# A change to a kernel

A Trainium2 kernel in raw Bass. Each change is traced through the code before it is run; then its result is given, and at the end why.

## The inputs

From the reference program:

~~~python
D_MODEL = 1024
BATCH = 1
SEQ = 512
DEPTH = 2
CHUNK = 64
Q_BLOCK = 128
N_MIXERS = 2
N_CONV_LAYERS = (DEPTH + 1) // 2
N_ATTN_LAYERS = DEPTH // 2
CONV_WIDTH = 31
N_HEADS = 8
HEAD_DIM = D_MODEL // N_HEADS // 2
V_DIM = 2 * HEAD_DIM
N_GROUPS = 4
EXPERTS_PER_GROUP = 8
N_EXPERTS = N_GROUPS * EXPERTS_PER_GROUP
TOP_K = 2
D_EXPERT = D_MODEL // 2
ROW_BLOCK = 256
EPS = 1e-6
kernel_name = "hybrid_conv_diffattn_hmoe"
_drawn_inputs = setup_inputs
def setup_inputs(seed: int = 0) -> dict:
    key = jax.random.key(seed)
    ks = iter(jax.random.split(key, 32))
    f32 = jnp.float32
    def nrm(shape, scale):
        return jax.random.normal(next(ks), shape, f32) * scale
    def gain(shape):
        return 1.0 + nrm(shape, 0.02)
    D, NC, NA = D_MODEL, N_CONV_LAYERS, N_ATTN_LAYERS
    return {
        "x": nrm((BATCH, SEQ, D), 1.0),
        "norm1_g": gain((DEPTH, D)),
        "norm2_g": gain((DEPTH, D)),
        "conv_w_in": nrm((NC, D, 2 * D), D ** -0.5),
        "conv_b_in": nrm((NC, 2 * D), 0.02),
        "conv_dw": nrm((NC, CONV_WIDTH, D), CONV_WIDTH ** -0.5),
        "conv_dw_b": nrm((NC, D), 0.02),
        "conv_ln_g": gain((NC, D)),
        "conv_ln_b": nrm((NC, D), 0.02),
        "conv_w_out": nrm((NC, D, D), D ** -0.5),
        "conv_b_out": nrm((NC, D), 0.02),
        "attn_w_qkv": nrm((NA, D, 3 * D), D ** -0.5),
        "attn_q_g": gain((NA, HEAD_DIM)),
        "attn_k_g": gain((NA, HEAD_DIM)),
        "attn_lq1": nrm((NA, HEAD_DIM), 0.1),
        "attn_lk1": nrm((NA, HEAD_DIM), 0.1),
        "attn_lq2": nrm((NA, HEAD_DIM), 0.1),
        "attn_lk2": nrm((NA, HEAD_DIM), 0.1),
        "attn_subln_g": gain((NA, V_DIM)),
        "attn_w_o": nrm((NA, D, D), D ** -0.5),
        "moe_w_grp": nrm((DEPTH, D, N_GROUPS), D ** -0.5),
        "moe_b_grp": nrm((DEPTH, N_GROUPS), 0.01),
        "moe_w_exp": nrm((DEPTH, D, N_EXPERTS), D ** -0.5),
        "moe_b_exp": nrm((DEPTH, N_EXPERTS), 0.01),
        "moe_w1": nrm((DEPTH, N_EXPERTS, D, D_EXPERT), D ** -0.5),
        "moe_w3": nrm((DEPTH, N_EXPERTS, D, D_EXPERT), D ** -0.5),
        "moe_w2": nrm((DEPTH, N_EXPERTS, D_EXPERT, D), D_EXPERT ** -0.5),
    }
def setup_inputs(seed=0):
    import zlib
    import numpy as np
    out = dict(_drawn_inputs(seed))
    spreads = {}
    factors = {'attn_q_g': 4.045,
     'attn_k_g': 3.078,
     'attn_lq1': 5.234,
     'attn_subln_g': 2.832,
     'moe_b_grp': 8.0,
     'moe_b_exp': 3.95}
    for name, (base, spread) in spreads.items():
        noise = np.random.default_rng([zlib.crc32(name.encode()), seed]).standard_normal(out[name].shape)
        drawn = base * np.exp(spread * noise) if base else spread * noise
        out[name] = __import__('jax').numpy.asarray(drawn.astype(out[name].dtype))
    for name, factor in factors.items():
        out[name] = (out[name] * factor).astype(out[name].dtype)
    return out
~~~

## The kernel

This version passes the check below. Parts that the changes do not touch are left out, as marked.

~~~python
import math
from contextlib import ExitStack
import concourse.bass as bass
from concourse import mybir
F32 = mybir.dt.float32
F16 = mybir.dt.float16
BF16 = mybir.dt.bfloat16
I32 = mybir.dt.int32
ALU = mybir.AluOpType
ACT = mybir.ActivationFunctionType
AX = mybir.AxisListType
P = 128
D = 1024
T = 512
NT = T // P
NC = D // P
EPS = 1e-6
# ... lines 18 to 23 stand in the diff
GROUPS = 4
PER_GROUP = 8
EXPERTS = GROUPS * PER_GROUP
D_EXPERT = 512
ROUTES = GROUPS + EXPERTS
SLOTS = 64
ASSIGN = 2 * T
OVER = (ASSIGN - 1) // (SLOTS + 1)
TILES = EXPERTS + OVER
STEPS = T // SLOTS - 1
RING = 6
UNIT = 4096
# ... lines 36 to 38 left out
MIX_UNITS = (6, 8)
MOE_UNITS = 3 * EXPERTS - 4
FIRST = (0, MIX_UNITS[0] + MOE_UNITS)
ROUTE_LOADS = 16 * (12 + 4 * LAYERS)
LAMBDA_INIT = 0.8 - 0.6 * math.exp(-0.3 * 1)
def trunk(nc, x, norm1_g, norm2_g, conv_w_in, conv_b_in, conv_dw, conv_dw_b, conv_ln_g, conv_ln_b,
# ... lines 45 to 50 left out
    def sem(name):
        return ctx.enter_context(nc.semaphore(name))
    with ctx:
        x_res = sb("x_res", [P, NT, D])
        hT = sb("hT", [P, NC, T])
# ... lines 56 to 58 left out
        area3 = sb("area3", [P, UNIT])
        scratch = sb("scratch", [P, 5632])
        ident = sb("ident", [P, P])
        ones = sb("ones", [P, P])
# ... lines 63 to 80 left out
        chan = sb("chan", [P, NC, TAPS + 5])
# ... lines 82 to 92 left out
        banks2 = [ctx.enter_context(nc.psum_tensor(f"banks{2 * i}_{2 * i + 1}", [P, 2, 512], F32)) for i in range(4)]
        bank = [banks2[i // 2][:, i % 2, :] for i in range(8)]
        xn_dram = [nc.dram_tensor(f"xn_dram{l}", [2 * T, D // 2], F32, kind="Internal").ap() for l in range(LAYERS)]
        y_dram = [nc.dram_tensor(f"y_dram{l}", [2 * ASSIGN, D // 2], F32, kind="Internal").ap() for l in range(LAYERS)]
# ... lines 97 to 102 left out
        unit_loaded = [sem(f"unit_loaded{i}") for i in range(RING)]
        extra_loaded = [sem(f"extra_loaded{k}") for k in range(4)]
        dve_chain, dve_taps = sem("dve_chain"), sem("dve_taps")
        act_chain = sem("act_chain")
        pool_chain = sem("pool_chain")
        ssq_done, std_done, xn_done = sem("ssq_done"), sem("std_done"), sem("xn_done")
        rstd_done = sem("rstd_done")
        xt_ready, xt_taken = sem("xt_ready"), sem("xt_taken")
        x_done = sem("x_done")
# ... lines 112 to 117 stand in the diff
        xn_stored, logits_ready, exp_in, exp_done = sem("xn_stored"), sem("logits_ready"), sem("exp_in"), sem("exp_done")
        picks_done, ranks_ready, hot_done, lists_ready, lists_done = (
            sem("picks_done"), sem("ranks_ready"), sem("hot_done"), sem("lists_ready"), sem("lists_done"))
        lists2_ready, lists2_done, ctl_done = sem("lists2_ready"), sem("lists2_done"), sem("ctl_done")
        qk_ready, qk_sq, q_ss, k_ss, q_copied, q_root, k_root, q_rs_done, k_done = (
            sem("qk_ready"), sem("qk_sq"), sem("q_ss"), sem("k_ss"), sem("q_copied"), sem("q_root"), sem("k_root"),
            sem("q_rs_done"), sem("k_done"))
        v_ready, v_done = sem("v_ready"), sem("v_done")
        s_ready, m_done, p_done, a_done = sem("s_ready"), sem("m_done"), sem("p_done"), sem("a_done")
        aT_ready, aT_done, o_ready, o_done, o_sq = sem("aT_ready"), sem("aT_done"), sem("o_ready"), sem("o_done"), sem("o_sq")
        on_std, on_done, oT_ready, oT_done = sem("on_std"), sem("on_done"), sem("oT_ready"), sem("oT_done")
# ... lines 129 to 155 left out
        def w_chunks(n):
            return unit(n).rearrange("p (c n) -> p c n", c=NC)
        xn = area1[:].rearrange("p (t f) -> p t f", t=NT)
        sq_ct = area1[:].rearrange("p (c t) -> p c t", c=NC)
        uT = area2[:].rearrange("p (c t) -> p c t", c=NC)
        chan_rows = area3[0:TAPS + 5, 0:D]
        b_wide = area2[:, 0:D]
        PAD = TAPS - 1
        u_buf = [scratch[:, b * (T + PAD):(b + 1) * (T + PAD)] for b in range(2)]
        base = 2 * (T + PAD)
        sg = [scratch[:, base + b * T:base + (b + 1) * T] for b in range(2)]
# ... lines 167 to 175 stand in the diff
        h_sb = [scratch[0:SLOTS, 3072 + s * 512:3584 + s * 512] for s in range(2)]
        hidT = [scratch[:, 4096 + s * 256:4352 + s * 256].rearrange("p (j k) -> p j k", j=4) for s in range(2)]
        y_sb = [scratch[:, 4608 + s * 512:5120 + s * 512] for s in range(2)]
        extra_units = (area3[:], hT[:].rearrange("p c t -> p (c t)"), area1[:], area2[:])
        r2 = lambda a, n: scratch[:, 3264 + a:3264 + a + n]
        lg_g = r2(0, NT * GROUPS).rearrange("p (t g) -> p t g", t=NT)
        lg_e = r2(16, NT * EXPERTS)
        sel = r2(256, NT * EXPERTS).rearrange("p (t e) -> p t e", t=NT)
# ... lines 184 to 187 left out
        both = r2(768, 64).bitcast(F16).rearrange("p (t e) -> p t e", t=NT)
# ... lines 189 to 206 left out
        ring3 = [area3[:, b * T:(b + 1) * T] for b in range(8)]
# ... lines 208 to 211 left out
        qk_sqb = [area1[:, c * T:(c + 1) * T] for c in range(2)]
        k_rs = area1[:, 4 * T:5 * T]
        k_std = area1[:, 2 * T:3 * T]
# ... lines 215 to 220 left out
        qk_bank = [bank[2], bank[3]]
        q_ss_bank = bank[4][:, 0:2 * NT]
        k_ss_bank = bank[0]
        v_bank, aT_bank, o_bank = bank[5], bank[6], bank[7]
# ... lines 225 to 236 left out
        def mix_bank(l, k):
            return bank[k % 4 + 2 * l]
        logit_bank = (bank[5], bank[1])
# ... lines 240 to 247 left out
        def _(sp):
            def mix_unit(n, src):
                sp.dma_start(w_chunks(n), src).then_inc(unit_loaded[n % RING], 16)
            def load_unit(dst, src, done):
                sp.dma_start(dst, src).then_inc(done, 16)
            def moe_weights(l, freed, meanwhile):
                n0 = FIRST[l] + MIX_UNITS[l]
# ... lines 255 to 263 left out
                def to_ring(r, src, *free):
                    n = n0 + r
                    sp.wait_ge(*free)
                    load_unit(unit(n), src, unit_loaded[n % RING])
                def to_extra(k, src, *free):
                    sp.wait_ge(*free)
                    load_unit(extra_units[k], src, extra_loaded[k])
# ... lines 271 to 277 left out
                to_extra(0, w3_of(2), mix_ready, 8 * (l + 1))
# ... lines 279 to 296 left out
                def over_tile(j, freed=None):
                    e = sp.value_load(ctl[0:1, bass.ds(j + 1, 1)], min_val=0, max_val=EXPERTS - 1)
                    for k, w in enumerate((w1_of(e), w3_of(e), w2_of(e))):
                        if freed:
                            sp.wait_ge(*freed[k])
                        load_unit(unit(n0 + MOE_UNITS + 3 + k), w, over_w[l] if k < 2 else over_w2[l])
# ... lines 303 to 315 left out
            for lo, hi in ((0, 16), (16, TAPS)):
                sp.dma_start(chan_rows[lo:hi, :], conv_dw[0, lo:hi]).then_inc(params_loaded, 16)
            parts = lambda ap: ap.rearrange("r (a n) -> r a n", a=16)
            for r, vec in enumerate((conv_dw_b, conv_ln_g, conv_ln_b, conv_b_in[:, 0:D], conv_b_in[:, D:2 * D])):
                sp.dma_start(parts(chan_rows[TAPS + r:TAPS + r + 1, :]), parts(vec)).then_inc(params_loaded, 16)
            mix_unit(0, cols_dram(w_in, 0))
            mix_unit(1, cols_dram(w_in, D))
            loaded(sp, 1)
            sp.dma_start(b_wide, conv_b_out.to_broadcast([P, D])).then_inc(bias_loaded, 16)
            mix_unit(2, cols_dram(w_in, 512))
            mix_unit(3, cols_dram(w_in, D + 512))
# ... lines 327 to 330 left out
            for s, (lo, vec) in enumerate(((0, attn_q_g), (64, attn_q_g), (0, attn_k_g), (64, attn_k_g))):
                sp.dma_start(qk_g[lo:lo + 64, s // 2:s // 2 + 1], vec[0].rearrange("(p o) -> p o", o=1)).then_inc(route_loaded, 16)
            sp.dma_start(sub_g[:], attn_subln_g[0].rearrange("(p o) -> p o", o=1)).then_inc(route_loaded, 16)
            for s, vec in enumerate((attn_lq1, attn_lk1, attn_lq2, attn_lk2)):
                sp.dma_start(lam_in[:, s, :], vec.to_broadcast([P, HEAD_DIM])).then_inc(route_loaded, 16)
# ... lines 336 to 341 left out
            n0 = FIRST[1]
            w_qkv, w_o = attn_w_qkv[0], attn_w_o[0]
            qkv_cols = (0, D, 2 * D, 512, D + 512, 2 * D + 512)
            done = main[0]
            def qkv_unit(n):
                mix_unit(n0 + n, cols_dram(w_qkv, qkv_cols[n]))
# ... lines 348 to 354 left out
            moe_weights(0, [(glu_ready, 4)] * 2 + [(glu_ready, 8)] * 2 + [(mix_ready, 4), (mix_ready, 8)], first_qkv)
# ... lines 356 to 362 left out
            for n in range(2):
                mix_unit(n0 + 6 + n, rows_dram(w_o, n * 512))
            moe_weights(1, [(v_ready, 4), (qk_ready, 15), (qk_ready, 16), (v_ready, 8), (mix_ready, 12), (mix_ready, 16)],
# ... lines 366 to 371 left out
        def _(pool):
            g = nc.gpsimd
            linked = [0]
            def link(ins):
                linked[0] += 1
                ins.then_inc(pool_chain, 1)
                pool.wait_ge(pool_chain, linked[0])
            g.memset(eps[:], EPS).then_inc(eps_ready, 1)
            link(g.memset(ones[:], 1.0))
# ... lines 381 to 390 left out
            for b in range(2):
                link(g.memset(u_buf[b][:, 0:PAD], 0.0))
# ... lines 393 to 398 left out
            link(g.memset(ident[:], 0.0))
            link(g.affine_select(out=ident[:], in_=ident[:], compare_op=ALU.not_equal, fill=1.0, base=0,
                                 pattern=[[-1, P]], channel_multiplier=1))
            link(g.memset(ones16[:], 1.0))
            link(g.affine_select(out=before16[:], in_=ones16[:], compare_op=ALU.is_gt, fill=0.0, base=0,
                                 pattern=[[1, P]], channel_multiplier=-1))
            g.memset(step_count[:], 0.0).then_inc(consts_ready, 1)
            pool.wait_ge(bias_loaded, 16)
            for t in range(NT):
# ... lines 408 to 414 stand in the diff
                    if w > 1:
                        pool.wait_ge(tap_added, k - 1)
                    g.tensor_tensor(pacc[ct % 2], pacc[ct % 2], tap[(k - 1) % TAP_BUFS], ALU.add).then_inc(tap_added, 1)
            def moe_rows(l):
                m, o = main[l], over[l]
                def gather(s, e, wait_at):
                    g.tensor_copy(at_in[:, s:s + 1], rows_in[:, bass.ds(e, 1)]).then_inc(at_copied[l], 1)
                    pool.wait_ge(at_copied[l], wait_at)
                    alone(pool)
                    g.indirect_dma_start(out=xe[s], out_offset=None, in_=xn_dram[l][:, :],
                                         in_offset=bass.IndirectOffsetOnAxis(ap=at_in[:, s:s + 1], axis=0),
                                         bounds_check=2 * T - 1, oob_is_err=False).then_inc(xe_loaded[l][s], 16)
# ... lines 427 to 441 left out
                for s in range(2):
                    g.indirect_dma_start(out=xe[s], out_offset=None, in_=xn_dram[l][:, :],
                                         in_offset=bass.IndirectOffsetOnAxis(ap=rows_in[:, s:s + 1], axis=0),
                                         bounds_check=2 * T - 1, oob_is_err=False).then_inc(xe_loaded[l][s], 16)
# ... lines 446 to 456 left out
                def over_gather(j):
# ... lines 458 to 460 left out
                    g.indirect_dma_start(out=xe[0], out_offset=None, in_=xn_dram[l][:, :],
                                         in_offset=bass.IndirectOffsetOnAxis(ap=at_in[:, 0:1], axis=0),
                                         bounds_check=2 * T - 1, oob_is_err=False).then_inc(over_xe[l], 16)
# ... lines 464 to 491 left out
        def _(act):
            a = nc.scalar
            linked = [0]
            def link(ins):
                linked[0] += 1
                ins.then_inc(act_chain, 1)
                act.wait_ge(act_chain, linked[0])
            act.wait_ge(eps_ready, 1)
            link(a.activation(small_at(21), eps[:], ACT.Sqrt))
            def norm_stats(n, t):
# ... lines 502 to 506 left out
                a.activation(std[:, t:t + 1], ssq[:, t:t + 1], ACT.Sqrt, bias=eps[:], scale=1.0 / D).then_inc(std_done, 1)
            def normalise(n, t):
                act.wait_ge(rstd_done, 4 * n + t + 1)
                a.activation(xn[:, t, :].rearrange("p (h q j) -> p h q j", h=2, j=4),
                             x_res[:, t, :].rearrange("p (q h j) -> p h q j", h=2, j=4), ACT.Copy,
                             scale=rstd[:, t:t + 1]).then_inc(xn_done, 1)
            for t in range(NT):
                norm_stats(N_PRE[0], t)
                normalise(N_PRE[0], t)
            def squares(ct):
                act.wait_ge(conv_done, ct + 1)
                a.activation(sq_ct[:, ct, :], uT[:, ct, :], ACT.Square).then_inc(sq_done, 1)
            act.wait_ge(chan_taken, 1)
            def gate(ct):
# ... lines 521 to 528 stand in the diff
                for w in range(POOL_TAPS):
                    k = ct * (POOL_TAPS - 1) + w - 1
                    dst = pacc[ct % 2] if w == 0 else tap[k % TAP_BUFS]
# ... lines 532 to 542 stand in the diff
                act.wait_ge(ln_x, ct + 1)
                a.activation(uT[:, ct, :], uT[:, ct, :], ACT.Silu, bias=chan[:, ct, TAPS + 2:TAPS + 3],
                             scale=chan[:, ct, TAPS + 1:TAPS + 2]).then_inc(ln_done, 1)
            def route(l):
                n = N_MOE[l]
                for t in range(NT):
                    norm_stats(n, t)
                    normalise(n, t)
                    act.wait_ge(xn_done, 4 * n + t + 1)
# ... lines 552 to 557 left out
            def silu_of(sems, s, e1):
                act.wait_ge(sems["up_ready"], e1)
                a.activation(s_sb[s][SLOTS:P, :], bank[2 + s][0:SLOTS, :], ACT.Silu).then_inc(sems["silu_done"], 1)
            def take_y(sems, s, e1):
                act.wait_ge(sems["y_ready"], e1)
                a.activation(y_sb[s], bank[6 + s][:], ACT.Copy).then_inc(sems["y_taken"], 1)
# ... lines 564 to 600 left out
            def qk_square(h, c):
                act.wait_ge(qk_ready, 2 * h + c + 1)
                a.activation(qk_sqb[c], qk_bank[c][:], ACT.Square).then_inc(qk_sq, 1)
                if c == 0:
                    a.activation(qT[h % 2], qk_bank[0][:], ACT.Copy).then_inc(q_copied, 1)
            def take_v(h):
# ... lines 607 to 609 left out
                a.activation(vh[h % 2].rearrange("p b f -> p (b f)"), v_bank[:], ACT.Copy).then_inc(v_done, 1)
            def probabilities(i):
# ... lines 612 to 616 left out
                for c in range(2):
                    a.activation(p_sb[i % 3][:, c, 0:W], score[:, c, 0:W], ACT.Exp, bias=mx_scaled[:, i % 4, c:c + 1],
                                 scale=q_rs[h % 2][:, 2 * b + c:2 * b + c + 1],
# ... lines 620 to 627 left out
            def take_aT(i):
# ... lines 629 to 632 left out
                a.activation(aT[i % 2][:, 0:P * (b + 1)], aT_bank[:, 0:P * (b + 1)], ACT.Copy).then_inc(aT_done, 1)
            for h, g, e in attention_steps():
# ... lines 635 to 654 left out
                if e is not None:
                    act.wait_ge(o_sq, NT * (e + 1))
                    cols = slice(NT * e, NT * (e + 1))
                    a.activation(o_std[:, cols], o_ssq[:, cols], ACT.Sqrt, bias=eps[:], scale=1.0 / P).then_inc(on_std, 1)
                if h is not None:
                    act.wait_ge(q_ss, h + 1)
                    a.activation(q_std, q_ss_bank, ACT.Sqrt, bias=eps[:], scale=1.0 / HEAD_DIM).then_inc(q_root, 1)
                    act.wait_ge(k_ss, h + 1)
                    a.activation(k_std, k_ss_bank[:], ACT.Sqrt, bias=eps[:], scale=1.0 / HEAD_DIM).then_inc(k_root, 1)
# ... lines 664 to 667 left out
        def _(dve):
            v = nc.vector
            linked = [0]
            def link(ins):
                linked[0] += 1
                ins.then_inc(dve_chain, 1)
                dve.wait_ge(dve_chain, linked[0])
            def invert_rms(n, t):
                dve.wait_ge(std_done, 4 * n + t + 1)
                v.reciprocal(rstd[:, t:t + 1], std[:, t:t + 1]).then_inc(rstd_done, 1)
            def take_hT(n, t):
                for h in range(2):
                    dve.wait_ge(xt_ready, 8 * n + 2 * t + h + 1)
                    v.tensor_tensor(hT[:, 4 * h:4 * h + 4, t * P:(t + 1) * P],
                                    bank[6 + h][:].rearrange("p (j t) -> p j t", j=4),
                                    norm_g[:, n, 4 * h:4 * h + 4].unsqueeze(2).to_broadcast([P, 4, P]),
                                    ALU.mult).then_inc(xt_taken, 1)
# ... lines 685 to 691 left out
            tap_count = [0]
            dve.wait_ge(chan_ready, 1)
            link(v.tensor_copy(chan[:], bank[5][:, 0:NC * (TAPS + 5)].rearrange("p (c r) -> p c r", c=NC)))
            v.memset(small_at(20), 0.0).then_inc(chan_taken, 1)
            def gated(ct):
                ub = u_buf[ct % 2]
                dve.wait_ge(gate_done, ct + 1)
                if ct >= 2:
                    dve.wait_ge(tap_made, (ct - 1) * POOL_TAPS)
                v.scalar_tensor_tensor(ub[:, PAD:PAD + T], bank[2 * (ct % 2)][:], chan[:, ct, TAPS + 3:TAPS + 4], sg[ct % 2],
                                       ALU.add, ALU.mult).then_inc(u_done, 1)
            gated(0)
            for ct in range(NC):
# ... lines 705 to 711 stand in the diff
                        dve.wait_ge(bias_added, NT)
                    if k >= 2:
                        dve.wait_ge(dve_taps, k0 + k - 1)
                    elif ct >= 1:
                        dve.wait_ge(conv_done, ct)
                    if k < 2:
                        ins = v.tensor_scalar(acc, ub[:, w:w + T], chan[:, ct, w:w + 1],
                                              chan[:, ct, TAPS:TAPS + 1] if k == 0 else 0.0, ALU.mult, ALU.add)
# ... lines 720 to 743 stand in the diff
                for n in range(2):
                    for t in range(NT):
                        k = NT * n + t
                        dve.wait_ge(mix_ready, 8 * l + k + 1)
                        xs = x_res[:, t, n * 512:(n + 1) * 512]
                        ins = v.tensor_tensor(xs, xs, mix_bank(l, k)[:], ALU.add)
                        if n == 0:
                            ins.then_inc(mix_taken, 1)
# ... lines 752 to 757 left out
            def route(l):
                bt = lambda ap, k: ap.unsqueeze(2).to_broadcast([P, ap.shape[1], k])
# ... lines 760 to 763 left out
                iota_g = iota_exp[:, 0:GROUPS].unsqueeze(1).to_broadcast([P, NT, GROUPS])
                iota_e = iota_exp[:].unsqueeze(1).to_broadcast([P, NT, EXPERTS])
                index_g = iota_tile[:, 0:GROUPS].unsqueeze(1).to_broadcast([P, NT, GROUPS])
                index_e = iota_tile[:, 0:EXPERTS].unsqueeze(1).to_broadcast([P, NT, EXPERTS])
                link(v.tensor_reduce(v4(0), lg_g, AX.X, ALU.max))
                link(v.tensor_tensor(g_dif, lg_g, bt(v4(0), GROUPS), ALU.subtract))
                v.tensor_scalar(g_eq, g_dif, 0.0, None, ALU.is_ge).then_inc(exp_in, 1)
                dve.wait_ge(exp_in, 2 * l + 1)
                link(v.scalar_tensor_tensor(g_cand, g_eq, -99.0, index_g, ALU.mult, ALU.add))
                link(v.tensor_reduce(v4(1), g_cand, AX.X, ALU.min))
                link(v.tensor_tensor(g_eq, iota_g, bt(v4(1), GROUPS), ALU.is_equal))
                link(v.tensor_scalar(g_eq, g_eq, BIG, -BIG, ALU.mult, ALU.add))
                link(v.tensor_tensor(sel.rearrange("p t e -> p (t e)").rearrange("p (k e) -> p k e", e=PER_GROUP),
                                     lg_e.rearrange("p (k e) -> p k e", e=PER_GROUP),
                                     bt(g_eq.rearrange("p t g -> p (t g)"), PER_GROUP), ALU.add))
                for k in range(2):
# ... lines 780 to 782 left out
                    link(v.scalar_tensor_tensor(tmp, tmp, -99.0, index_e, ALU.mult, ALU.add))
                    link(v.tensor_reduce(v8(0)[:, k * NT:(k + 1) * NT], tmp, AX.X, ALU.min))
                    link(v.tensor_tensor(pick[k], iota_e, bt(v8(0)[:, k * NT:(k + 1) * NT], EXPERTS), ALU.is_equal))
                    if k == 0:
                        link(v.scalar_tensor_tensor(sel, pick[0], -BIG, sel, ALU.mult, ALU.add))
                v.tensor_tensor(both, pick[0], pick[1], ALU.add).then_inc(picks_done, 1)
                v.tensor_tensor(v4(3), v4(5), v4(2), ALU.subtract).then_inc(exp_in, 1)
                dve.wait_ge(ranks_ready, l + 1)
                link(v.tensor_copy(rank, bank[4][:, 0:P].rearrange("p (t e) -> p t e", t=NT)))
                link(v.tensor_copy(count, bank[4][:, P:P + EXPERTS]))
                cmp_e = cmp.rearrange("p (e s) -> p e s", s=STEPS)
                link(v.tensor_tensor(cmp_e, bt(count, STEPS), steps[:].unsqueeze(1).to_broadcast([P, EXPERTS, STEPS]), ALU.is_gt))
                link(v.tensor_reduce(tiles_e, cmp_e, AX.X, ALU.add))
                link(v.tensor_tensor_scan(tiles_inc, ones[:, 0:EXPERTS], tiles_e, 0.0, ALU.mult, ALU.add))
                link(v.tensor_tensor(tiles_base, tiles_inc, tiles_e, ALU.subtract))
                two = lambda ap: ap.unsqueeze(1).to_broadcast([P, 2, NT * EXPERTS])
                eight = lambda ap: ap.rearrange("p (a e) -> p a e", e=EXPERTS)
                link(v.tensor_tensor(tmp2.rearrange("p (k n) -> p k n", k=2), picks.rearrange("p (k n) -> p k n", k=2),
                                     two(rank.rearrange("p t e -> p (t e)")), ALU.mult))
                link(v.tensor_reduce(v8(1), eight(tmp2), AX.X, ALU.add))
                link(v.tensor_tensor(eight(tmp2), eight(picks), tiles_base.unsqueeze(1).to_broadcast([P, 2 * NT, EXPERTS]), ALU.mult))
                link(v.tensor_reduce(v8(2), eight(tmp2), AX.X, ALU.add))
                cmp_a = cmp[:, 0:2 * NT * STEPS].rearrange("p (a s) -> p a s", s=STEPS)
                link(v.tensor_tensor(cmp_a, bt(v8(1), STEPS), steps[:].unsqueeze(1).to_broadcast([P, 2 * NT, STEPS]), ALU.is_ge))
                link(v.tensor_reduce(v8(3), cmp_a, AX.X, ALU.add))
                link(v.scalar_tensor_tensor(v8(4), v8(3), -float(SLOTS), v8(1), ALU.mult, ALU.add))
                link(v.tensor_scalar(v8(0), v8(0), 99.0, None, ALU.add))
                link(v.scalar_tensor_tensor(v8(5), v8(3), float(EXPERTS - 1), v8(2), ALU.add, ALU.add))
                link(v.tensor_tensor(v8(5), v8(5), v8(0), ALU.subtract))
                link(v.scalar_tensor_tensor(v8(5), v8(3), 0.0, v8(5), ALU.is_gt, ALU.mult))
                link(v.tensor_tensor(v8(5), v8(5), v8(0), ALU.add))
                link(v.tensor_tensor(hot_slot, iota_slot[:].unsqueeze(1).to_broadcast([P, 2 * NT, P]), bt(v8(4), P), ALU.is_equal))
                link(v.tensor_tensor(hot_tile, iota_tile[:].unsqueeze(1).to_broadcast([P, 2 * NT, TILES]), bt(v8(5), TILES), ALU.is_equal))
                v.tensor_tensor(hot_token, hot_tile, bt(token2[:].rearrange("p k t -> p (k t)"), TILES), ALU.mult).then_inc(hot_done, 1)
                dve.wait_ge(hot_done, 2 * l + 1)
                v.tensor_tensor(hot_tile, hot_tile, bt(assign2[:].rearrange("p k t -> p (k t)"), TILES), ALU.mult).then_inc(hot_done, 1)
                dve.wait_ge(lists_ready, l + 1)
                v.tensor_scalar(rows_in[:], bank[4][:, 256:256 + TILES], far_in[:], None, ALU.add).then_inc(lists_done, 1)
                oc = over_cmp[0:1, :].rearrange("p (j e) -> p j e", e=EXPERTS)
                link(v.tensor_tensor(oc, tiles_inc[0:1, :].unsqueeze(1).to_broadcast([1, OVER, EXPERTS]),
                                     iota_tile[0:1, 0:OVER].unsqueeze(2).to_broadcast([1, OVER, EXPERTS]), ALU.is_le))
                link(v.tensor_reduce(over_e[0:1, 1:OVER + 1], oc, AX.X, ALU.add))
# ... lines 825 to 827 left out
                v.tensor_scalar(rows_out[:], bank[6][:, 0:TILES], far_out[:], None, ALU.add).then_inc(lists2_done, 1)
                dve.wait_ge(exp_done, 2 * l + 1)
                link(v.tensor_reduce(v4(6), g_exp, AX.X, ALU.add))
                dve.wait_ge(exp_done, 2 * l + 2)
                link(v.tensor_scalar(v4(7), v4(4), 1.0, None, ALU.add))
                link(v.tensor_tensor(v4(6), v4(6), v4(7), ALU.mult))
                link(v.reciprocal(gates[:, 0, :], v4(6)))
                link(v.tensor_tensor(gates[:, 1, :], gates[:, 0, :], v4(4), ALU.mult))
            def take_xT(l, sems, s, e1):
                n = N_MOE[l]
                dve.wait_ge(sems["xT_ready"], e1)
                v.tensor_tensor(xeT[s].rearrange("p j h k -> p (j h) k"),
                                bank[s][:].rearrange("p (c k) -> p c k", k=SLOTS),
                                gain_jh[n], ALU.mult).then_inc(sems["xT_taken"], 1)
            def hidden(sems, s, e1):
                dve.wait_ge(sems["silu_done"], e1)
                v.tensor_tensor(h_sb[s], s_sb[s][SLOTS:P, :], bank[2 + s][SLOTS:P, :], ALU.mult).then_inc(sems["h_done"], 1)
            def take_hid(sems, s, e1):
                dve.wait_ge(sems["hid_ready"], e1)
                v.tensor_copy(hidT[s].rearrange("p j k -> p (j k)"), bank[4 + s][:, 0:256]).then_inc(sems["hid_taken"], 1)
            gain_jh = {}
            for l in range(LAYERS):
                n = N_MOE[l]
                g8 = gain_sb[:, l, :]
                gain_jh[n] = g8.unsqueeze(2).to_broadcast([P, NC, SLOTS])
            def experts(l):
# ... lines 854 to 874 left out
                for t in range(NT):
                    dve.wait_ge(y_loaded[t], 16 * (l + 1))
                    for k in range(2):
                        ins = v.scalar_tensor_tensor(x_res[:, t, :], y_in[t][:, k * D:(k + 1) * D], gates[:, k, t:t + 1],
                                                     x_res[:, t, :], ALU.mult, ALU.add)
# ... lines 880 to 897 left out
            link(v.tensor_scalar(qk_g[:, 1:2], qk_g[:, 1:2], qk_g[:, 0:1], HEAD_DIM ** -0.5, ALU.mult, ALU.mult))
            link(v.tensor_scalar(sub_g[:], sub_g[:], 1.0 - LAMBDA_INIT, None, ALU.mult))
            for c in range(2):
                link(v.tensor_tensor(lam_in[:, 2 * c, :], lam_in[:, 2 * c, :], lam_in[:, 2 * c + 1, :], ALU.mult))
                ins = v.tensor_reduce(lam_t[:, c:c + 1], lam_in[:, 2 * c, :], AX.X, ALU.add)
# ... lines 903 to 907 left out
            link(v.tensor_tensor(neg_lam, lam_t[:, 3:4], lam_t[:, 2:3], ALU.subtract))
            link(v.tensor_scalar(neg_lam, neg_lam, -LAMBDA_INIT, None, ALU.add))
            def maxima(i):
# ... lines 911 to 914 left out
                v.tensor_tensor(mx_scaled[:, i % 4, :], mx[:, i, :], q_rs[h % 2][:, 2 * b:2 * b + 2], ALU.mult).then_inc(m_done, 1)
            def combine(i):
                W = P * (pairs[i][1] + 1)
                dve.wait_ge(p_done, 2 * i + 2)
                v.reciprocal(o_r[:, i:i + 1], ps[:, i, 0:1])
                link(v.reciprocal(r1c[:, i:i + 1], ps[:, i, 1:2]))
                link(v.tensor_scalar(r1c[:, i:i + 1], ps[:, i, 0:1], r1c[:, i:i + 1], neg_lam, ALU.mult, ALU.mult))
                if i >= 2:
                    dve.wait_ge(aT_ready, i - 1)
                v.scalar_tensor_tensor(a_sb[i % 2][:, 0:W], p_sb[i % 3][:, 1, 0:W], r1c[:, i:i + 1],
                                       p_sb[i % 3][:, 0, 0:W], ALU.mult, ALU.add).then_inc(a_done, 1)
            def take_o(i):
                h, b = pairs[i]
                dve.wait_ge(o_ready, i + 1)
                v.tensor_scalar(oh[h % 2][:, b, :], o_bank[:, 0:P], o_r[:, i:i + 1], None, ALU.mult).then_inc(o_done, 1)
            def scale_q(h):
                dve.wait_ge(q_root, h + 1)
                v.reciprocal(q_rs[h % 2], q_std).then_inc(q_rs_done, 1)
            def norm_k(h):
                dve.wait_ge(k_root, h + 1)
                link(v.reciprocal(k_rs, k_std))
                v.scalar_tensor_tensor(kT[h % 2], qk_bank[1][:], qk_g[:, 1:2], k_rs, ALU.mult, ALU.mult).then_inc(k_done, 1)
            for h, g, e in attention_steps():
# ... lines 938 to 952 left out
                if e is not None:
                    dve.wait_ge(on_std, e + 1)
                    cols = slice(NT * e, NT * (e + 1))
                    link(v.reciprocal(o_rn[:, cols], o_std[:, cols]))
                    v.tensor_tensor(oh[e % 2], oh[e % 2], o_rn[:, cols].unsqueeze(2).to_broadcast([P, NT, P]),
                                    ALU.mult).then_inc(on_done, 1)
# ... lines 959 to 962 left out
                if e is not None:
                    dve.wait_ge(oT_ready, e + 1)
                    v.tensor_scalar(oT[:, e, :], aT_bank[:], sub_g[:], None, ALU.mult).then_inc(oT_done, 1)
# ... lines 966 to 969 left out
        def _(pe):
            mm = nc.tensor.matmul
            def transpose_xn(n, t):
                pe.wait_ge(xn_done, 4 * n + t + 1)
                for h in range(2):
# ... lines 975 to 977 left out
                    for j in range(4):
                        last = nc.tensor.transpose(bank[6 + h][:, j * P:(j + 1) * P],
                                                   xn[:, t, h * 512 + j:h * 512 + j + 509:4], ident[:])
                    last.then_inc(xt_ready, 1)
            def stay_warm(n, dst):
                for _ in range(n):
                    mm(dst[:], ident[:], x_res[:, 0, 0:512], start=True, stop=True)
            def project(dst, w, src, cols, start=True, stop=True):
                for c in range(NC):
                    last = mm(dst, w[:, c, cols], src[:, c, :], start=start and c == 0, stop=stop and c == NC - 1)
                return last
            pe.wait_ge(consts_ready, 1)
            for t in range(NT):
# ... lines 991 to 998 stand in the diff
                for ct in range(NC):
                    last = nc.tensor.transpose(bank[5][:, ct * R:(ct + 1) * R], chan_rows[:, ct * P:(ct + 1) * P], ident[0:R, 0:R])
                last.then_inc(chan_ready, 1)
            pe.wait_ge(xt_taken, 8)
            for ct in range(NC):
                ua, ug = (0, 1) if ct < 4 else (2, 3)
                loaded(pe, ua)
                loaded(pe, ug)
                if ct >= 2:
                    pe.wait_ge(u_done, ct - 1)
                cols = slice((ct % 4) * P, (ct % 4 + 1) * P)
                project(bank[2 * (ct % 2)][:], w_chunks(ua), hT, cols)
                last = project(bank[2 * (ct % 2) + 1][:], w_chunks(ug), hT, cols)
                last.then_inc(glu_ready, 1)
                if ct == 0:
                    columns()
                if ct == 3:
                    pe.wait_ge(chan_taken, 1)
# ... lines 1017 to 1028 stand in the diff
                        if n == 1:
# ... lines 1030 to 1036 stand in the diff
                        if n == 1 and t >= 1:
                            transpose_xn(N_MOE[l], t - 1)
                        if n == 1 and t >= 2:
                            logits(l, t - 2)
                transpose_xn(N_MOE[l], NT - 1)
                logits(l, NT - 2)
                logits(l, NT - 1)
            def logits(l, t):
                if l == 0 and t == 0:
                    pe.wait_ge(route_loaded, ROUTE_LOADS)
                dst = logit_bank[l][:, t * ROUTES:(t + 1) * ROUTES]
                pe.wait_ge(xt_taken, 8 * N_MOE[l] + 2 * t + 2)
                for c in range(NC):
                    mm(dst, hT[:, c, t * P:(t + 1) * P], w_route[:, l, c, :], start=c == 0, stop=False)
                last = mm(dst, ones[0:1, :], b_route[:, l, :], start=False, stop=True)
                if t == NT - 1:
                    last.then_inc(logits_ready, 1)
            def route(l):
                pe.wait_ge(picks_done, l + 1)
                for t in range(NT):
                    for u in range(t + 1):
                        mm(bank[4][:, t * EXPERTS:(t + 1) * EXPERTS], ones16[:] if u < t else before16[:], both[:, u, :],
                           start=u == 0, stop=u == t)
                for u in range(NT):
                    last = mm(bank[4][:, P:P + EXPERTS], ones16[:], both[:, u, :], start=u == 0, stop=u == NT - 1)
                last.then_inc(ranks_ready, 1)
                pe.wait_ge(hot_done, 2 * l + 1)
                for a in range(2 * NT):
                    last = mm(bank[4][:, 256:256 + TILES], hot_slot[:, a, :], hot_token[:, a, :], start=a == 0, stop=a == 2 * NT - 1)
                last.then_inc(lists_ready, 1)
                pe.wait_ge(hot_done, 2 * l + 2)
                for a in range(2 * NT):
                    last = mm(bank[6][:, 0:TILES], hot_slot[:, a, :], hot_tile[:, a, :], start=a == 0, stop=a == 2 * NT - 1)
                last.then_inc(lists2_ready, 1)
                stay_warm(4, bank[7])
            def rows_T(sems, s):
                for j in range(4):
                    last = nc.tensor.transpose(bank[s][:, j * P:(j + 1) * P], xe[s][:, j:j + 509:4], ident[:])
                last.then_inc(sems["xT_ready"], 1)
            def up(sems, s, w1, w3, e1):
                pe.wait_ge(sems["xT_taken"], e1)
                w1c, w3c = (w.rearrange("p (c n) -> p c n", c=NC) for w in (w1, w3))
                for h in range(2):
                    for j in range(4):
                        c = 4 * h + j
                        for q, w in ((0, w1c), (1, w3c)):
                            last = mm(bank[2 + s][q * SLOTS:(q + 1) * SLOTS, :], xeT[s][:, j, h, :], w[:, c, :],
                                      start=c == 0, stop=c == NC - 1)
                return last
            def hid_T(sems, s, e1):
                pe.wait_ge(sems["h_done"], e1)
                alone(pe)
                for j in range(4):
                    last = nc.tensor.transpose(bank[4 + s][:, j * SLOTS:(j + 1) * SLOTS], h_sb[s][:, j:j + 509:4],
                                               ident[0:SLOTS, 0:SLOTS])
                last.then_inc(sems["hid_ready"], 1)
            def down(sems, s, w2, e1):
                pe.wait_ge(sems["hid_taken"], e1)
                w2c = w2.rearrange("p (j n) -> p j n", j=4)
                for j in range(4):
                    for q in range(2):
                        last = mm(bank[6 + s][q * SLOTS:(q + 1) * SLOTS, :], hidT[s][:, j, :], w2c[:, j, q * 512:(q + 1) * 512],
                                  start=j == 0, stop=j == 3)
                return last
            def experts(l):
                m = main[l]
                n0 = FIRST[l] + MIX_UNITS[l]
                def in_ring(r, i=0):
                    n = n0 + r
# ... lines 1106 to 1145 left out
                n1 = n0 + MOE_UNITS + 3
# ... lines 1147 to 1156 left out
            mix_out(0, 4, uT)
# ... lines 1158 to 1163 left out
            n0 = FIRST[1]
            pe.wait_ge(xt_taken, 8 * (N_PRE[1] + 1))
            def qk_half(h, c, half):
                u = n0 + 3 * (h // 4) + c
# ... lines 1168 to 1171 left out
                for k in range(4 * half, 4 * half + 4):
                    last = mm(qk_bank[c][:], w_chunks(u)[:, k, (h % 4) * P:(h % 4 + 1) * P], hT[:, k, :], start=k == 0, stop=k == NC - 1)
                if half == 1:
                    last.then_inc(qk_ready, 1)
            def q_squares(h):
# ... lines 1177 to 1179 left out
                for t in range(NT):
                    last = mm(q_ss_bank[:, 2 * t:2 * t + 2], qk_sqb[0][:, t * P:(t + 1) * P], halves[:, 0:HEAD_DIM + 1:HEAD_DIM],
                              start=True, stop=True)
                last.then_inc(q_ss, 1)
            def k_squares(h):
                pe.wait_ge(qk_sq, 2 * h + 2)
                pe.wait_ge(q_copied, h + 1)
                mm(k_ss_bank[:], halves[:], qk_sqb[1], start=True, stop=True).then_inc(k_ss, 1)
            def v_half(h, half):
                u = n0 + 3 * (h // 4) + 2
# ... lines 1190 to 1193 left out
                for t in (2 * half, 2 * half + 1):
                    for k in range(NC):
                        last = mm(v_bank[:, t * P:(t + 1) * P], hT[:, k, t * P:(t + 1) * P],
                                  w_chunks(u)[:, k, (h % 4) * P:(h % 4 + 1) * P], start=k == 0, stop=k == NC - 1)
                if half == 1:
                    last.then_inc(v_ready, 1)
            def scores(i):
# ... lines 1201 to 1207 left out
                for c in range(2):
                    lo, hi = c * HEAD_DIM, (c + 1) * HEAD_DIM
                    mm(score[:, c, 0:W], qT[h % 2][lo:hi, b * P:(b + 1) * P], kT[h % 2][lo:hi, 0:W], start=True, stop=False,
                       skip_group_check=True)
                for c in range(2):
                    last = mm(score[:, c, W - CHUNK:W], mask_row[:], mask_col[:], start=False, stop=True,
                              skip_group_check=True)
                last.then_inc(s_ready, 1)
            def transposed(i):
# ... lines 1217 to 1220 left out
                if b == 0 and h >= 2:
                    pe.wait_ge(oT_done, h - 1)
                for k in range(b + 1):
                    last = nc.tensor.transpose(aT_bank[:, k * P:(k + 1) * P], a_sb[i % 2][:, k * P:(k + 1) * P], ident[:])
                last.then_inc(aT_ready, 1)
            def weighted(i):
# ... lines 1227 to 1232 left out
                for k in range(b + 1):
                    last = mm(o_bank[:, 0:P], aT[i % 2][:, k * P:(k + 1) * P], vh[h % 2][:, k, :], start=k == 0, stop=k == b)
                last.then_inc(o_ready, 1)
            def output_T(e):
# ... lines 1237 to 1239 left out
                for b in range(NT):
                    last = nc.tensor.transpose(aT_bank[:, b * P:(b + 1) * P], oh[e % 2][:, b, :], ident[:])
                last.then_inc(oT_ready, 1)
            def output_ahead(c):
                if c == 0:
                    loaded(pe, n0 + 6)
                    pe.wait_ge(v_done, HEADS)
                pe.wait_ge(oT_done, c + 1)
                for k in range(ahead[1]):
                    mm(mix_bank(1, k)[:], oT[:, c, k * P:(k + 1) * P], w_chunks(n0 + 6)[:, c, :], start=c == 0, stop=False)
# ... lines 1250 to 1301 left out
            mix_out(1, n0 + 6, oT)
# ... lines 1303 to 1309 left out
def kernel(**inputs):
# ... lines 1311 to 1319 left out
    args.append(nc.dram_tensor("out_x", (1, T, D), F32, kind="ExternalOutput").ap())
    trunk(nc, *args)
    return run_bass_kernel_spmd(nc, [arrays], core_ids=[0]).results[0]["out_x"]
~~~

## The check

Each version is built for the chip and then run in the instruction-level simulator with its race detector on. The run must end, and the outputs must be finite and agree with the reference within bounds. A version can fail by a data race, a semaphore race, a deadlock, NaN or inf, wrong values, a read of memory that it has not written, or a refusal by the build. The simulator fills memory that was never written with NaN and refuses most reads of bytes that still belong to an earlier tile. The race detector takes semaphore waits and drains, with what follows from them, as order. Queue order serves between TensorE's matmuls and transposes, except in the row-tile case below; on another engine it does not order a compute instruction's write after an earlier compute instruction's read, whatever the distance. It also counts as data races, when nothing orders them, two engines on one PSUM bank and 32-partition quadrant, reads included; two matmuls from different row tiles of one tiling mode into one bank and quadrant; and two Pool instructions in which different Q7 cores both read or both write the same 16 partitions, the cores being counted from each operand's start partition. A wait on an engine's compute instruction covers its earlier compute instructions. Most reads of SBUF or PSUM bytes last written under another tensor's name are refused, padding included.

## Change 1, to the kernel above

~~~diff
--- before.py
+++ after.py
@@ -18,6 +18,8 @@
 TAPS = 31
 TAP_BUFS = 3
 POOL_TAPS = 12
+PE_TAPS = 21
+ROWS = 32
 HEADS = 8
 HEAD_DIM = 64
 CHUNK = 64
@@ -112,6 +114,7 @@
         chan_ready, chan_taken = sem("chan_ready"), sem("chan_taken")
         glu_ready, gate_done, u_done = sem("glu_ready"), sem("gate_done"), sem("u_done")
         tap_made, tap_added, conv_done, sq_done = sem("tap_made"), sem("tap_added"), sem("conv_done"), sem("sq_done")
+        diag_done, pe_taps_done, ln_rs, ln_wide = sem("diag_done"), sem("pe_taps_done"), sem("ln_rs"), sem("ln_wide")
         stats_ready, ln_var, ln_std, ln_x, ln_done = sem("stats_ready"), sem("ln_var"), sem("ln_std"), sem("ln_x"), sem("ln_done")
         bias_loaded, bias_added = sem("bias_loaded"), sem("bias_added")
         mix_ready, mix_taken = sem("mix_ready"), sem("mix_taken")
@@ -167,9 +170,9 @@
         tap = [scratch[:, base + (2 + b) * T:base + (3 + b) * T] for b in range(TAP_BUFS)]
         pacc = [scratch[:, base + (5 + b) * T:base + (6 + b) * T] for b in range(2)]
         sums = (bank[6], bank[7])
-        ln_mu = area3[:, 1024:1024 + T]
-        ln_r = area3[:, 1024 + T:1024 + 2 * T]
-        ln_t = area3[:, 1024 + 2 * T:1024 + 3 * T]
+        diag = [area3[:, w * P:(w + 1) * P] for w in range(PE_TAPS)]
+        ln_mu, ln_r, ln_t = (area3[:, (PE_TAPS + k) * P:(PE_TAPS + k + 1) * P] for k in range(3))
+        mu_wide, r_wide = bank[6], bank[7]
         xe = [scratch[:, s * 512:(s + 1) * 512] for s in range(2)]
         xeT = [scratch[:, 1024 + s * 512:1536 + s * 512].rearrange("p (j h k) -> p j h k", j=4, h=2) for s in range(2)]
         s_sb = [scratch[:, 2048 + s * 512:2560 + s * 512] for s in range(2)]
@@ -408,7 +411,7 @@
                 pool.wait_ge(xn_done, t + 1)
                 g.tensor_tensor(x_res[:, t, :], x_res[:, t, :], b_wide, ALU.add).then_inc(bias_added, 1)
             k = 0
-            for ct in range(NC):
+            for ct in range(NC - 1):
                 for w in range(1, POOL_TAPS):
                     k += 1
                     pool.wait_ge(tap_made, ct * POOL_TAPS + w + 1)
@@ -521,8 +524,14 @@
                 act.wait_ge(glu_ready, ct + 1)
                 a.activation(sg[ct % 2], bank[2 * (ct % 2) + 1][:], ACT.Sigmoid,
                              bias=chan[:, ct, TAPS + 4:TAPS + 5]).then_inc(gate_done, 1)
+            def next_diag():
+                w = diags[0]
+                if w < PE_TAPS:
+                    a.activation(diag[w], ident[:], ACT.Copy, scale=chan[:, NC - 1, w:w + 1]).then_inc(diag_done, 1)
+                diags[0] += 1
+            diags = [0]
             gate(0)
-            for ct in range(NC):
+            for ct in range(NC - 1):
                 act.wait_ge(u_done, ct + 1)
                 if ct >= 2:
                     act.wait_ge(conv_done, ct - 1)
@@ -532,11 +541,16 @@
                     if w >= 1 and k >= TAP_BUFS:
                         act.wait_ge(tap_added, k - TAP_BUFS + 1)
                     a.activation(dst, u_buf[ct % 2][:, w:w + T], ACT.Copy, scale=chan[:, ct, w:w + 1]).then_inc(tap_made, 1)
-                    if w == POOL_TAPS // 2 and ct + 1 < NC:
+                    if w == (POOL_TAPS // 2 if ct < NC - 2 else 4):
                         gate(ct + 1)
-                if ct >= 1:
+                    if 1 <= ct < NC - 2 and w % 2 == 1 and w >= 3:
+                        next_diag()
+                    if ct == NC - 2 and w == 5:
+                        squares(ct - 1)
+                if 1 <= ct < NC - 2:
                     squares(ct - 1)
-            squares(NC - 1)
+            for ct in (NC - 2, NC - 1):
+                squares(ct)
             act.wait_ge(ln_var, 1)
             a.activation(ln_r, ln_t, ACT.Sqrt, bias=eps[:]).then_inc(ln_std, 1)
             for ct in range(NC):
@@ -705,7 +719,8 @@
                 ub = u_buf[ct % 2]
                 dve.wait_ge(u_done, ct + 1)
                 k0 = tap_count[0]
-                for k, w in enumerate(range(POOL_TAPS, TAPS)):
+                taps = range(POOL_TAPS if ct < NC - 1 else PE_TAPS, TAPS)
+                for k, w in enumerate(taps):
                     acc = sums[k % 2]
                     dst = uT[:, ct, :] if w == TAPS - 1 else acc
                     if ct == 0 and w >= TAPS - 2:
@@ -720,24 +735,32 @@
                     else:
                         ins = v.scalar_tensor_tensor(dst, ub[:, w:w + T], chan[:, ct, w:w + 1], acc, ALU.mult, ALU.add)
                     ins.then_inc(dve_taps, 1)
-                tap_count[0] += TAPS - POOL_TAPS
-                if ct + 1 < NC:
+                    if ct == NC - 2 and k == 3:
+                        gated(NC - 1)
+                tap_count[0] += len(taps)
+                if ct + 1 < NC - 1:
                     gated(ct + 1)
                 dve.wait_ge(dve_taps, tap_count[0])
-                dve.wait_ge(tap_added, (ct + 1) * (POOL_TAPS - 1))
-                last = sums[(TAPS - POOL_TAPS) % 2]
-                link(v.tensor_tensor(last, pacc[ct % 2], last, ALU.add))
-                v.tensor_tensor(uT[:, ct, :], uT[:, ct, :], last, ALU.add).then_inc(conv_done, 1)
+                last = sums[len(taps) % 2]
+                if ct < NC - 1:
+                    dve.wait_ge(tap_added, (ct + 1) * (POOL_TAPS - 1))
+                    link(v.tensor_tensor(last, pacc[ct % 2], last, ALU.add))
+                    v.tensor_tensor(uT[:, ct, :], uT[:, ct, :], last, ALU.add).then_inc(conv_done, 1)
+                else:
+                    link(v.tensor_tensor(uT[:, ct, :], uT[:, ct, :], last, ALU.add))
+                    dve.wait_ge(pe_taps_done, 1)
+                    v.tensor_tensor(uT[:, ct, :], uT[:, ct, :], bank[0][:], ALU.add).then_inc(conv_done, 1)
             dve.wait_ge(stats_ready, 1)
-            link(v.tensor_scalar(ln_mu, bank[4][:], 1.0 / D, None, ALU.mult))
+            link(v.tensor_scalar(ln_mu, bank[4][:, 0:P], 1.0 / D, None, ALU.mult))
             link(v.tensor_tensor(ln_t, ln_mu, ln_mu, ALU.mult))
-            link(v.scalar_tensor_tensor(ln_t, bank[5][:], 1.0 / D, ln_t, ALU.mult, ALU.subtract))
+            link(v.scalar_tensor_tensor(ln_t, bank[5][:, 0:P], 1.0 / D, ln_t, ALU.mult, ALU.subtract))
             v.tensor_scalar(ln_t, ln_t, 0.0, None, ALU.max).then_inc(ln_var, 1)
             dve.wait_ge(ln_std, 1)
-            link(v.reciprocal(ln_r, ln_r))
+            v.reciprocal(ln_r, ln_r).then_inc(ln_rs, 1)
+            dve.wait_ge(ln_wide, 1)
             for ct in range(NC):
-                link(v.tensor_tensor(uT[:, ct, :], uT[:, ct, :], ln_mu, ALU.subtract))
-                v.tensor_tensor(uT[:, ct, :], uT[:, ct, :], ln_r, ALU.mult).then_inc(ln_x, 1)
+                link(v.tensor_tensor(uT[:, ct, :], uT[:, ct, :], mu_wide, ALU.subtract))
+                v.tensor_tensor(uT[:, ct, :], uT[:, ct, :], r_wide, ALU.mult).then_inc(ln_x, 1)
             def add_mix(l):
                 if l == 0:
                     dve.wait_ge(bias_added, NT)
@@ -991,8 +1014,23 @@
                 transpose_xn(N_PRE[0], t)
             def stats(ct):
                 pe.wait_ge(sq_done, ct + 1)
-                mm(bank[4][:], ones[:], uT[:, ct, :], start=ct == 0, stop=ct == NC - 1)
-                return mm(bank[5][:], ones[:], sq_ct[:, ct, :], start=ct == 0, stop=ct == NC - 1)
+                for dst, src in ((bank[4], uT), (bank[5], sq_ct)):
+                    for t in range(NT):
+                        last = mm(dst[t * ROWS:(t + 1) * ROWS, 0:P], ones[:, 0:ROWS], src[:, ct, t * P:(t + 1) * P],
+                                  start=ct == 0, stop=ct == NC - 1)
+                return last
+            def last_taps(lo, hi):
+                if lo == 0:
+                    pe.wait_ge(diag_done, PE_TAPS)
+                    pe.wait_ge(u_done, NC)
+                for w in range(lo, hi):
+                    last = mm(bank[0][:], diag[w], u_buf[(NC - 1) % 2][:, w:w + T], start=w == 0, stop=w == PE_TAPS - 1)
+                return last
+            def spread(dst, src):
+                for t in range(NT):
+                    last = mm(dst[:, t * P:(t + 1) * P], ones[t * ROWS:t * ROWS + 1, :], src[t * ROWS:t * ROWS + 1, :],
+                              start=True, stop=True)
+                return last
             def columns():
                 pe.wait_ge(params_loaded, 16 * 7)
                 R = TAPS + 5
@@ -1017,12 +1055,26 @@
                 if ct >= 3:
                     stats(ct - 3)
             stats(NC - 3)
+            last_taps(0, PE_TAPS - 4)
             stats(NC - 2)
+            last_taps(PE_TAPS - 4, PE_TAPS).then_inc(pe_taps_done, 1)
             stats(NC - 1).then_inc(stats_ready, 1)
+            pe.wait_ge(ln_var, 1)
+            spread(mu_wide, ln_mu)
+            pe.wait_ge(ln_rs, 1)
+            spread(r_wide, ln_r).then_inc(ln_wide, 1)
             def mix_out(l, n0, src):
                 for n in range(2):
                     loaded(pe, n0 + n)
-                for n in range(2):
+                if l == 0:
+                    for c in range(NC):
+                        pe.wait_ge(ln_done, c + 1)
+                        for t in range(NT):
+                            last = mm(mix_bank(l, t)[:], src[:, c, t * P:(t + 1) * P], w_chunks(n0)[:, c, :],
+                                      start=c == 0, stop=c == NC - 1)
+                            if c == NC - 1:
+                                last.then_inc(mix_ready, 1)
+                for n in range(1 - l, 2):
                     for t in range(NT):
                         k = NT * n + t
                         dst = mix_bank(l, k)
@@ -1030,7 +1082,7 @@
                             pe.wait_ge(mix_taken, NT * l + t + 1)
                         for c in range(NC - 1 if k < ahead[l] else 0, NC):
                             if k == 0:
-                                pe.wait_ge((ln_done, oT_done)[l], c + 1)
+                                pe.wait_ge(oT_done, c + 1)
                             last = mm(dst[:], src[:, c, t * P:(t + 1) * P], w_chunks(n0 + n)[:, c, :],
                                       start=c == 0, stop=c == NC - 1)
                         last.then_inc(mix_ready, 1)
~~~

### Trace

1. Hunks in order.
- Constants `PE_TAPS = 21` and `ROWS = 32` are added.
- Semaphores `diag_done`, `pe_taps_done`, `ln_rs`, `ln_wide` are added.
- `diag` takes `area3` columns 0 to 2687. `ln_mu`, `ln_r`, `ln_t` take 2688 to 3071 as [128, 128]. `mu_wide` and `r_wide` name banks 6 and 7.
- Pool sums taps for ct 0 to 6 only.
- ACT builds diagonals in ct 1 to 5, its tap loop stops at ct 6, and gate and squares positions move.
- DVE runs taps 21 to 30 for ct 7 and adds `bank[0]`; the mean and variance are computed in [128, 128] form.
- PE: `stats` is split into four 32-partition outputs; `last_taps` and `spread` are new.
- `mix_out` for l = 0 runs c outermost over four banks.

2. Are there enough diagonals? `if 1 <= ct < NC - 2 and w % 2 == 1 and w >= 3` gives w = 3, 5, 7, 9, 11 for ct 1 to 5, which is 25 calls. `if w < PE_TAPS` lets 21 of them issue, so `pe.wait_ge(diag_done, PE_TAPS)` is met exactly.
The diagonals overwrite `chan_rows` (columns 0 to 1023 of `area3`). ACT has passed `act.wait_ge(chan_taken, 1)`, which follows `chan_ready` from the PE transposes that read those rows. `ident` is ordered by the same chain, since PE waited on `consts_ready`. The space is inside 4096 columns. Closed.

3. Does gate 7 get in safely? At ct = 6, `w == 4` runs gate(7), which waits `glu_ready` 8; PE's ct = 7 projection first waits `u_done` 6, so gated(5) has read `sg[1]` and bank 2.
DVE at ct = 6, k = 3 calls gated(7), waiting `gate_done` 8 and `tap_made` 6 × 12 = 72, so ACT's reads of `u_buf[1]` for ct 5 are over. DVE's own reads are covered by the `dve_taps` wait at the end of ct 5. ACT needs `u_done` 7 for ct 6, given at the end of ct 5. No cycle.

4. Could ACT, DVE and PE wait in a ring at the end? ACT at ct 6, w = 5 does squares(5), needing `conv_done` 6, which DVE gives before starting ct 6. Pool then gets all 84 `tap_made`, and reaches `tap_added` 77, which DVE needs at ct 6.
DVE at ct 7 waits `pe_taps_done`. PE before that needs `sq_done` 6 and 7, `diag_done` 21 and `u_done` 8, none of which depends on ct 7's convolution sum. `stats(7)` comes afterwards. Closed.

5. Are the ct 7 sums right? Ten taps: k = 8 lands in `sums[0]`, k = 9 (w = 30) writes `uT` from `sums[1]`, and `last = sums[10 % 2]` is `sums[0]`. For 19 taps, `last` is `sums[1]`. PE covers w 0 to 20 and DVE 21 to 30, with the bias once, at k = 0. `link` separates the `uT` write from the next add. Only one tensor input is in PSUM each time. Correct.

6. `bank[0]` for `last_taps`: its previous reader is gated(6) on DVE, and `u_done` 8 covers it. The group is interleaved with `stats(6)`, but that writes banks 4 and 5, so no `start` clears it. Later `mix_bank(0, 0)` reuses bank 0 only after `ln_done` 1, well after `conv_done` 8. Ordered.

7. New `stats`: `dst[t * ROWS:(t + 1) * ROWS, 0:P]` with `ones[:, 0:ROWS]` has K = 128 and M = 32, so these are column tiles 0, 32, 64, 96 of one bank. The Trainium skill's PSUM page lets different column tiles use one bank on disjoint partitions, and `start` clears only the written quadrant. Each quadrant starts at ct = 0 and stops at ct = 7. All 128 partitions of columns 0 to 127 get written, as `bank[4][:, 0:P]` needs. `bank[5]` is free since PE waits `chan_taken` at ct = 3. Fine.

8. The small statistics: `ln_mu` and `ln_t` steps are linked; `ln_var` releases ACT's square root; `ln_std` releases the reciprocal; `ln_rs` releases PE. `ln_var` also covers DVE's last reads of banks 6 and 7 (the sums), so PE may write `mu_wide`. Between engines this holds.

9. Now `spread`: `mm(dst[:, t * P:(t + 1) * P], ones[t * ROWS:t * ROWS + 1, :], src[t * ROWS:t * ROWS + 1, :], ...)`. Run it:
- t = 0: operands on partition 0, output bank 6, columns 0 to 127, partitions 0 to 127.
- t = 1: operands on partition 32, output bank 6, columns 128 to 255, partitions 0 to 127.
- t = 2: partition 64, columns 256 to 383.
- t = 3: partition 96, columns 384 to 511.

Which part of the array does each use? The contraction is one row, and the TensorE page takes the row tile from where the operands start in SBUF: rows 0, 32, 64, 96. So four row tiles of one tiling mode (32 rows by 128 columns) all write bank 6 in all four quadrants. Disjoint columns do not help: the guard is by bank and quadrant.

10. Does anything order them? The loop has no `then_inc`, no wait and no drain between the four; only `spread(r_wide, ln_r).then_inc(ln_wide, 1)` marks the very last one. Queue order serves TensorE pairs except across row tiles of one tiling mode that write one bank and quadrant. The PSUM page says that different row tiles cannot access one bank at the same time and that software must synchronise them; it measured error 1004 from such pairs. Could the printed kernel's other row-tiled pair show a shelter? `scores` uses rows 0 to 63 and 64 to 127, but writes `score[:, c, 0:W]`, a different c for each; that gives no cover to two tiles in one bank. `alone(pe)` is not called in `spread`. So t = 0 and t = 1 into bank 6 are unordered, and the same recurs in bank 7.

11. Remaining: `mix_out(0)` waits `ln_done` c + 1 for each c, writes banks 0 to 3 once each, and gives four `mix_ready`; `range(1 - l, 2)` then runs n = 1 for l = 0 and both for l = 1. The counts stay at 8 per layer. The operands of the final normalisation hold one PSUM input each.

12. Weighing: all semaphore counts, tap splits and reuse of `area3` close. The one fault is `spread`, four row tiles writing one PSUM bank and quadrant with nothing between them. It is in the program on every schedule, and values would otherwise be right. The forecast is a data race on bank 6, reported at the second matmul of the first `spread`.

Verdict before the run: it fails with a data race (chance of passing: 5 in 100).

### Result

The version failed with a data race.

~~~text
PsumBankConflict: PSUM bank conflict (core 0): PE WRITE(banks6_7) and the earlier PE WRITE(banks6_7) both use PSUM bank 6, partitions 0-31, and nothing orders them: the earlier instruction is PE instruction #254 and engine PE is only synchronized with PE instructions through #253. PSUM collision: two Tensor Engine matmuls from different row tiles (stationary operands at SBUF partitions 0 and 32, tiling mode 32x128) write the same PSUM bank quadrant (partitions 0-127 and 0-127) without ordering. The PE array runs different row tiles of one tiling mode concurrently; on trn2 this is NRT error 1004 (PSUM_COLLISION) at 4 or more fp32 columns per matmul and silently wrong sums at 1-2 columns.
Prior Instruction I-3902 :  PE Matmult wait:S[ln_var]>=1 out=[dt.float32@banks6_7_set:[[1024, 128], [1, 128]]] in=[dt.float32@area3_set+2688:[[4096, 1], [1, 128]], dt.float32@ones_set:[[128, 1], [1, 128]]] start_tensor_calc=True stop_tensor_calc=True tile_size=(32, 128) tile_position=(0, 0) 
Current Instruction I-3903 :  PE Matmult out=[dt.float32@banks6_7_set+128:[[1024, 128], [1, 128]]] in=[dt.float32@area3_set+133760:[[4096, 1], [1, 128]], dt.float32@ones_set+4096:[[128, 1], [1, 128]]] start_tensor_calc=True stop_tensor_calc=True tile_size=(32, 128) tile_position=(32, 0) 
~~~

## Trying a fix

Steps 9 and 10 found it: I-3902 at tile_position (0, 0) and I-3903 at (32, 0) are the t = 0 and t = 1 matmuls of `spread(mu_wide, ln_mu)`. Each successive matmul needs its predecessor's completion; `spread(r_wide, ln_r)` repeats the slip in bank 7.

~~~diff
--- before.py
+++ after.py
@@ -758,5 +758,5 @@
             dve.wait_ge(ln_std, 1)
             v.reciprocal(ln_r, ln_r).then_inc(ln_rs, 1)
-            dve.wait_ge(ln_wide, 1)
+            dve.wait_ge(ln_wide, 2 * NT)
             for ct in range(NC):
                 link(v.tensor_tensor(uT[:, ct, :], uT[:, ct, :], mu_wide, ALU.subtract))
@@ -1027,9 +1027,9 @@
                     last = mm(bank[0][:], diag[w], u_buf[(NC - 1) % 2][:, w:w + T], start=w == 0, stop=w == PE_TAPS - 1)
                 return last
-            def spread(dst, src):
+            def spread(k, dst, src):
                 for t in range(NT):
-                    last = mm(dst[:, t * P:(t + 1) * P], ones[t * ROWS:t * ROWS + 1, :], src[t * ROWS:t * ROWS + 1, :],
-                              start=True, stop=True)
-                return last
+                    mm(dst[:, t * P:(t + 1) * P], ones[t * ROWS:t * ROWS + 1, :], src[t * ROWS:t * ROWS + 1, :],
+                       start=True, stop=True).then_inc(ln_wide, 1)
+                    pe.wait_ge(ln_wide, NT * k + t + 1)
             def columns():
                 pe.wait_ge(params_loaded, 16 * 7)
@@ -1061,7 +1061,7 @@
             stats(NC - 1).then_inc(stats_ready, 1)
             pe.wait_ge(ln_var, 1)
-            spread(mu_wide, ln_mu)
+            spread(0, mu_wide, ln_mu)
             pe.wait_ge(ln_rs, 1)
-            spread(r_wide, ln_r).then_inc(ln_wide, 1)
+            spread(1, r_wide, ln_r)
             def mix_out(l, n0, src):
                 for n in range(2):
~~~

Every `spread` matmul now increments `ln_wide`, and PE waits for that count before issuing the next, so no two row tiles meet in bank 6 or 7. The counts run 1 to 4 and 5 to 8; DVE waits for 8, which covers both wide banks. Each increment follows the wait on the previous one, so no semaphore race or ring arises. The remaining risk is a later fault in the reordered `mix_out`, whose printed counts close. Chance of passing: 88 in 100.

The patched version passed the check.

The run confirms that `ln_wide` waits between the row tiles clear the race and that DVE's wait for 8 is met; no chip ran it. This cures the fault and keeps `spread`, giving up the overlap of the four row tiles in each bank. Two of the eight PE waits, those at t = 3, are more than the banks need: the first precedes a move to bank 7, the second the end of `spread`. Bank 7's waits were not tested alone.

## Why change 1 failed

The deciding rule is on the Trainium skill's PSUM page: different row tiles may not access one PSUM bank at the same time, and software has to order them. Queue order gives no cover there, and disjoint columns do not help.

Before the change, `mm(bank[4][:], ones[:], uT[:, ct, :], ...)` contracted all 128 rows and left the sums at full width, so these statistics used no row tiles.

A chip would be harmed: the page measured error 1004 at four or more fp32 columns per matmul, and here there are 128.

The trace in hindsight. Steps 9 and 10 decided it and hold, and step 12 named the reported pair. Recounted: 25 diagonal calls for 21 diagonals, 72 and 84 `tap_made`, 77 `tap_added`, ten taps ending with `sums[0]`, `area3` columns up to 3071.

Step 10 rested its `scores` comparison on the left-out definition of `score`. The count for `range(1 - l, 2)` in step 11 holds, while `ahead` is left out. The patched version keeps the column-tiled `stats`, so the simulator accepts it. Bank 7 would likely have conflicted in the same way; no run left it unordered with bank 6 mended.

To carry over. When a change slices matmul operands at SBUF partitions 32, 64 or 96 with a short contraction, check whether different row tiles of one tiling mode write one PSUM bank and quadrant without a wait or drain between them, even at disjoint columns.
